# Extra warm-up matmuls on the Tensor engine around the last expert's hidden transpose, and a new operand for the warm-up helper

A Trainium2 kernel in raw Bass, reviewed for correctness before it was run.

## The reference

~~~python
import functools
import jax, jax.numpy as jnp
from jax import lax
import numpy as np
D_MODEL = 1024
BATCH = 1
SEQ = 512
DEPTH = 1
DEC_BATCH = 8
DEC_SEQ = 8
PAST_LEN = 2048
PAGE_SIZE = 128
A_GROUPS = ((128, 1), (512, 4), (2048, 16))
A_N_GROUPS = 3
A_HEADS = 8
A_HEAD_DIM = 64
A_WIDTH = A_HEADS * A_HEAD_DIM
A_STEPS = 128
A_BLOCK = 128
B_CHUNK = 128
B_GROUPS = 8
B_WIDTH = D_MODEL
B_GROUP_DIM = B_WIDTH // B_GROUPS
MOE_GROUPS = 4
MOE_EXPERTS_PER_GROUP = 4
MOE_EXPERTS = MOE_GROUPS * MOE_EXPERTS_PER_GROUP
MOE_TOP_K = 2
MOE_HIDDEN = 512
EPS = 1e-6
IN_COLS = 3 * A_N_GROUPS * A_WIDTH + 2 * B_WIDTH + 2 * D_MODEL
kernel_name = 'hybrid_dilated_attn_sgu_hmoe_step'
def alibi_slopes():
    n = A_N_GROUPS * A_HEADS
    e = jnp.arange(1, n + 1, dtype=jnp.float32)
    return jnp.exp2(-8.0 * e / n).reshape(A_N_GROUPS, A_HEADS)
def adaln(c, w, b, n):
    mod = jax.nn.silu(c) @ w + b
    return jnp.split(mod, n, axis=-1)
def rmsnorm_mod(x, gain, shift, scale):
    xf = x.astype(jnp.float32)
    y = xf * lax.rsqrt(jnp.mean(jnp.square(xf), axis=-1, keepdims=True) + EPS)
    y = y * gain.astype(jnp.float32) * (1.0 + scale[:, None, :].astype(jnp.float32)) + shift[:, None, :].astype(jnp.float32)
    return y.astype(x.dtype)
def layernorm(x, g, b):
    xf = x.astype(jnp.float32)
    mu = jnp.mean(xf, axis=-1, keepdims=True)
    var = jnp.mean(jnp.square(xf - mu), axis=-1, keepdims=True)
    return ((xf - mu) * lax.rsqrt(var + EPS) * g.astype(jnp.float32) + b.astype(jnp.float32)).astype(x.dtype)
def in_projection(h, w_in):
    z = h @ w_in
    b, s, _ = z.shape
    n_qkv = 3 * A_N_GROUPS * A_WIDTH
    qkv = z[..., :n_qkv].reshape(b, s, 3, A_N_GROUPS, A_HEADS, A_HEAD_DIM)
    o = n_qkv
    u = jax.nn.gelu(z[..., o:o + B_WIDTH])
    v = jax.nn.gelu(z[..., o + B_WIDTH:o + 2 * B_WIDTH])
    o = o + 2 * B_WIDTH
    ga = jax.nn.sigmoid(z[..., o:o + D_MODEL])
    gb = jax.nn.sigmoid(z[..., o + D_MODEL:o + 2 * D_MODEL])
    return qkv, u, v, ga, gb
def dilated_attn_prompt(q, k, v, dil, slopes):
    b, s, h, dh = q.shape
    n_steps = s // dil
    nb = -(-n_steps // A_BLOCK)
    pad = nb * A_BLOCK - n_steps
    def to_blocks(t):
        t = t.reshape(b, n_steps, dil, h, dh)
        t = jnp.pad(t, ((0, 0), (0, pad), (0, 0), (0, 0), (0, 0)))
        return t.reshape(b, nb, A_BLOCK, dil, h, dh)
    def with_prev(t):
        prev = jnp.pad(t[:, :-1], ((0, 0), (1, 0), (0, 0), (0, 0), (0, 0), (0, 0)))
        return jnp.concatenate([prev, t], axis=2)
    qb = to_blocks(q)
    kc = with_prev(to_blocks(k))
    vc = with_prev(to_blocks(v))
    scores = jnp.einsum('bnqrhd,bnkrhd->bnrhqk', qb, kc, preferred_element_type=jnp.float32) * (dh ** -0.5)
    qi = jnp.arange(A_BLOCK)[:, None]
    ki = jnp.arange(2 * A_BLOCK)[None, :]
    delta = qi + A_BLOCK - ki
    band = (delta >= 0) & (delta <= A_STEPS)
    has_prev = (jnp.arange(nb) > 0)[:, None, None] | (ki >= A_BLOCK)[None]
    valid = band[None] & has_prev
    dist = (delta * dil).astype(jnp.float32)
    scores = scores - slopes[:, None, None] * dist[None]
    scores = jnp.where(valid[None, :, None, None], scores, -jnp.inf)
    m = jnp.max(scores, axis=-1, keepdims=True)
    p = jnp.exp(scores - m)
    den = jnp.sum(p, axis=-1)
    o = jnp.einsum('bnrhqk,bnkrhd->bnqrhd', p, vc.astype(jnp.float32))
    den = jnp.transpose(den, (0, 1, 4, 2, 3))
    lse = jnp.transpose(m[..., 0], (0, 1, 4, 2, 3)) + jnp.log(den)
    o = o / den[..., None]
    o = o.reshape(b, nb * A_BLOCK, dil, h, dh)[:, :n_steps].reshape(b, s, h, dh)
    lse = lse.reshape(b, nb * A_BLOCK, dil, h)[:, :n_steps].reshape(b, s, h)
    return o, lse
def dilated_attn_sample(q, k_new, v_new, k_buf, v_buf, dil, slopes):
    buf, t, dh = k_buf.shape[1], q.shape[1], q.shape[-1]
    kc = jnp.concatenate([k_buf, k_new.astype(k_buf.dtype)], axis=1)
    vc = jnp.concatenate([v_buf, v_new.astype(v_buf.dtype)], axis=1)
    j = jnp.arange(A_STEPS + 1)
    idx = buf + jnp.arange(t)[:, None] - dil * j[None, :]
    valid = idx >= 0
    idx = jnp.maximum(idx, 0)
    kg = kc[:, idx]
    vg = vc[:, idx]
    scores = jnp.einsum('bthd,btjhd->bhtj', q, kg, preferred_element_type=jnp.float32) * (dh ** -0.5)
    scores = scores - slopes[:, None, None] * (dil * j).astype(jnp.float32)[None, None, :]
    scores = jnp.where(valid[None, None], scores, -jnp.inf)
    m = jnp.max(scores, axis=-1, keepdims=True)
    p = jnp.exp(scores - m)
    den = jnp.sum(p, axis=-1)
    o = jnp.einsum('bhtj,btjhd->bthd', p, vg.astype(jnp.float32)) / jnp.transpose(den, (0, 2, 1))[..., None]
    lse = jnp.transpose(m[..., 0] + jnp.log(den), (0, 2, 1))
    return o, lse
def combine_groups(outs, lses):
    w = jax.nn.softmax(jnp.stack(lses, axis=0), axis=0)
    return jnp.sum(w[..., None] * jnp.stack(outs, axis=0), axis=0)
def mixer_a_prompt(qkv, slopes):
    outs, lses, new_kv = [], [], []
    for g, (win, dil) in enumerate(A_GROUPS):
        q, k, v = qkv[:, :, 0, g], qkv[:, :, 1, g], qkv[:, :, 2, g]
        o, lse = dilated_attn_prompt(q, k, v, dil, slopes[g])
        outs.append(o)
        lses.append(lse)
        keep = min(win, q.shape[1])
        new_kv.append(jnp.stack([k[:, -keep:], v[:, -keep:]], axis=2))
    return combine_groups(outs, lses), new_kv
def mixer_a_sample(qkv, caches, slopes):
    outs, lses, new_kv = [], [], []
    for g, (win, dil) in enumerate(A_GROUPS):
        q, k, v = qkv[:, :, 0, g], qkv[:, :, 1, g], qkv[:, :, 2, g]
        kv_buf = caches[g]
        o, lse = dilated_attn_sample(q, k, v, kv_buf[:, :, 0], kv_buf[:, :, 1], dil, slopes[g])
        outs.append(o)
        lses.append(lse)
        new_kv.append(jnp.stack([k, v], axis=2))
    return combine_groups(outs, lses), new_kv
def spatial_gating(u, v, w_s, b_s):
    b, s, _ = v.shape
    cl = min(s, B_CHUNK)
    vb = v.reshape(b, s // cl, cl, B_GROUPS, B_GROUP_DIM)
    w = jnp.where(jnp.tril(jnp.ones((cl, cl), dtype=bool)), w_s[:, :cl, :cl], 0.0)
    mixed = jnp.einsum('gts,bnsgc->bntgc', w, vb) + jnp.transpose(b_s[:, :cl])[None, None, :, :, None]
    return u * mixed.reshape(b, s, B_WIDTH).astype(u.dtype)
def hier_moe(h, w_rg, b_rg, w_re, b_re, w_gate, w_up, w_down):
    b, s, d = h.shape
    x = h.reshape(b * s, d)
    g_logits = (x @ w_rg + b_rg).astype(jnp.float32)
    g_prob, g_idx = lax.top_k(jax.nn.softmax(g_logits, axis=-1), 1)
    e_logits = (jnp.einsum('nd,gde->nge', x, w_re) + b_re).astype(jnp.float32)
    e_logits = jnp.take_along_axis(e_logits, g_idx[:, :, None], axis=1)[:, 0]
    e_top, e_idx = lax.top_k(e_logits, MOE_TOP_K)
    weights = jax.nn.softmax(e_top, axis=-1) * g_prob
    expert = g_idx * MOE_EXPERTS_PER_GROUP + e_idx
    combine = jnp.einsum('nk,nke->ne', weights, jax.nn.one_hot(expert, MOE_EXPERTS, dtype=jnp.float32))
    hg = jnp.einsum('nd,edf->nef', x, w_gate)
    hu = jnp.einsum('nd,edf->nef', x, w_up)
    act = (jax.nn.silu(hg) * hu).astype(jnp.float32) * combine[:, :, None]
    y = jnp.einsum('nef,efd->nd', act.astype(x.dtype), w_down)
    return y.reshape(b, s, d)
def decoder_layer(x, c, attend, w_ada, b_ada, norm1_g, norm2_g, w_in, sgu_ln_g, sgu_ln_b, sgu_w, sgu_b,
                  w_pa, w_pb, w_o, w_rg, b_rg, w_re, b_re, w_gate, w_up, w_down):
    sh1, sc1, gt1, sh2, sc2, gt2 = adaln(c, w_ada, b_ada, 6)
    h = rmsnorm_mod(x, norm1_g, sh1, sc1)
    qkv, u, v, ga, gb = in_projection(h, w_in)
    o_a, new_kv = attend(qkv)
    vn = layernorm(v, sgu_ln_g, sgu_ln_b)
    o_b = spatial_gating(u, vn, sgu_w, sgu_b)
    b, s = x.shape[:2]
    pa = o_a.reshape(b, s, A_WIDTH).astype(x.dtype) @ w_pa
    pb = o_b @ w_pb
    x = x + gt1[:, None, :] * ((ga * pa + gb * pb) @ w_o)
    h = rmsnorm_mod(x, norm2_g, sh2, sc2)
    x = x + gt2[:, None, :] * hier_moe(h, w_rg, b_rg, w_re, b_re, w_gate, w_up, w_down)
    return x, new_kv, vn
def setup_inputs(seed: int = 0) -> dict:
    key = jax.random.key(seed)
    ks = iter(jax.random.split(key, 40))
    def nrm(shape, scale):
        return jax.random.normal(next(ks), shape, jnp.float32) * scale
    L, D = DEPTH, D_MODEL
    x_prompt = nrm((BATCH, SEQ, D), 1.0)
    x_sample = nrm((DEC_BATCH, DEC_SEQ, D), 1.0)
    cache_kv_w128 = nrm((L, DEC_BATCH, min(A_GROUPS[0][0], PAST_LEN), 2, A_HEADS, A_HEAD_DIM), 1.0)
    cache_kv_w512 = nrm((L, DEC_BATCH, min(A_GROUPS[1][0], PAST_LEN), 2, A_HEADS, A_HEAD_DIM), 1.0)
    cache_kv_w2048 = nrm((L, DEC_BATCH, min(A_GROUPS[2][0], PAST_LEN), 2, A_HEADS, A_HEAD_DIM), 1.0)
    c_prompt = nrm((BATCH, D), 1.0)
    c_sample = nrm((DEC_BATCH, D), 1.0)
    return {
        'x_prompt': x_prompt,
        'x_sample': x_sample,
        'cache_kv_w128': cache_kv_w128,
        'cache_kv_w512': cache_kv_w512,
        'cache_kv_w2048': cache_kv_w2048,
        'c_prompt': c_prompt,
        'c_sample': c_sample,
        'w_ada': nrm((L, D, 6 * D), 0.5 * D ** -0.5),
        'b_ada': nrm((L, 6 * D), 0.02),
        'norm1_g': 1.0 + nrm((L, D), 0.05),
        'norm2_g': 1.0 + nrm((L, D), 0.05),
        'w_in': nrm((L, D, IN_COLS), D ** -0.5),
        'sgu_ln_g': 1.0 + nrm((L, B_WIDTH), 0.05),
        'sgu_ln_b': nrm((L, B_WIDTH), 0.02),
        'sgu_w': jnp.tril(nrm((L, B_GROUPS, B_CHUNK, B_CHUNK), B_CHUNK ** -0.5)),
        'sgu_b': 1.0 + nrm((L, B_GROUPS, B_CHUNK), 0.1),
        'w_pa': nrm((L, A_WIDTH, D), A_WIDTH ** -0.5),
        'w_pb': nrm((L, B_WIDTH, D), B_WIDTH ** -0.5),
        'w_o': nrm((L, D, D), D ** -0.5),
        'w_route_group': nrm((L, D, MOE_GROUPS), D ** -0.5),
        'b_route_group': nrm((L, MOE_GROUPS), 0.01),
        'w_route_expert': nrm((L, MOE_GROUPS, D, MOE_EXPERTS_PER_GROUP), D ** -0.5),
        'b_route_expert': nrm((L, MOE_GROUPS, MOE_EXPERTS_PER_GROUP), 0.01),
        'w_gate': nrm((L, MOE_EXPERTS, D, MOE_HIDDEN), D ** -0.5),
        'w_up': nrm((L, MOE_EXPERTS, D, MOE_HIDDEN), D ** -0.5),
        'w_down': nrm((L, MOE_EXPERTS, MOE_HIDDEN, D), MOE_HIDDEN ** -0.5),
        'normf_g': 1.0 + nrm((D,), 0.05),
        'w_ada_final': nrm((D, 2 * D), 0.5 * D ** -0.5),
        'b_ada_final': nrm((2 * D,), 0.02),
    }
def reference(x_prompt, x_sample, cache_kv_w128, cache_kv_w512, cache_kv_w2048, c_prompt, c_sample,
              w_ada, b_ada, norm1_g, norm2_g, w_in, sgu_ln_g, sgu_ln_b, sgu_w, sgu_b, w_pa, w_pb, w_o,
              w_route_group, b_route_group, w_route_expert, b_route_expert, w_gate, w_up, w_down,
              normf_g, w_ada_final, b_ada_final):
    slopes = alibi_slopes()
    hp, hs = x_prompt, x_sample
    kv_p = ([], [], [])
    kv_s = ([], [], [])
    v_s = []
    for l in range(DEPTH):
        lw = (w_ada[l], b_ada[l], norm1_g[l], norm2_g[l], w_in[l], sgu_ln_g[l], sgu_ln_b[l], sgu_w[l], sgu_b[l],
              w_pa[l], w_pb[l], w_o[l], w_route_group[l], b_route_group[l], w_route_expert[l], b_route_expert[l],
              w_gate[l], w_up[l], w_down[l])
        attend_p = functools.partial(mixer_a_prompt, slopes=slopes)
        hp, new_p, _ = decoder_layer(hp, c_prompt, attend_p, *lw)
        attend_s = functools.partial(mixer_a_sample,
                                     caches=(cache_kv_w128[l], cache_kv_w512[l], cache_kv_w2048[l]),
                                     slopes=slopes)
        hs, new_s, vn_s = decoder_layer(hs, c_sample, attend_s, *lw)
        for g in range(A_N_GROUPS):
            kv_p[g].append(new_p[g])
            kv_s[g].append(new_s[g])
        v_s.append(vn_s)
    shp, scp = adaln(c_prompt, w_ada_final, b_ada_final, 2)
    y_prompt = rmsnorm_mod(hp, normf_g, shp, scp)
    shs, scs = adaln(c_sample, w_ada_final, b_ada_final, 2)
    y_sample = rmsnorm_mod(hs, normf_g, shs, scs)
    new_kv_w128_prompt = jnp.stack(kv_p[0], axis=0)
    new_kv_w512_prompt = jnp.stack(kv_p[1], axis=0)
    new_kv_w2048_prompt = jnp.stack(kv_p[2], axis=0)
    new_kv_w128_sample = jnp.stack(kv_s[0], axis=0)
    new_kv_w512_sample = jnp.stack(kv_s[1], axis=0)
    new_kv_w2048_sample = jnp.stack(kv_s[2], axis=0)
    new_sgu_v_sample = jnp.stack(v_s, axis=0)
    return (y_prompt, y_sample, new_kv_w128_prompt, new_kv_w512_prompt, new_kv_w2048_prompt,
            new_kv_w128_sample, new_kv_w512_sample, new_kv_w2048_sample, new_sgu_v_sample)
_drawn_inputs = setup_inputs
def setup_inputs(seed=0):
    import zlib
    import numpy as np
    out = dict(_drawn_inputs(seed))
    spreads = {}
    factors = {'cache_kv_w128': 5.943,
     'cache_kv_w512': 2.905,
     'norm2_g': 3.394,
     'sgu_ln_b': 2.753,
     'sgu_b': 4.274,
     'b_route_group': 8.0,
     'b_route_expert': 8.0,
     'cache_kv_w2048': 4.329}
    for name, (base, spread) in spreads.items():
        noise = np.random.default_rng([zlib.crc32(name.encode()), seed]).standard_normal(out[name].shape)
        drawn = base * np.exp(spread * noise) if base else spread * noise
        out[name] = __import__('jax').numpy.asarray(drawn.astype(out[name].dtype))
    for name, factor in factors.items():
        out[name] = (out[name] * factor).astype(out[name].dtype)
    return out
~~~

## The kernel before

This version passed the check below.

Parts that the change does not touch are left out, as marked.

~~~python
from contextlib import ExitStack
import numpy as np
import concourse.bass as bass
from concourse import mybir
F32 = mybir.dt.float32
F32R = mybir.dt.float32r
U32 = mybir.dt.uint32
ALU = mybir.AluOpType
ACT = mybir.ActivationFunctionType
AX = mybir.AxisListType
P = 128
D = 1024
KD = D // P
SEQ, NB, NT = 512, 8, 8
NS = NB * NT
TILES = 5
ROWS = [P] * 4 + [NS]
TOK = SEQ + NS
H, DH = 8, 64
AW = H * DH
DILS = (1, 4, 16)
WINS = (128, 512, 2048)
STEPS = 128
CH = 512
E_ALL, FF = 16, 512
CAP = 128
EROWS = 640
EPS = 1e-6
NEG = -1e30
SLOTS = 4
SLOT = 4096
HALF = SLOT // 2
NC_CLS = (1, 4, 8)
CLS0 = (0, 1, 5)
XT = 13
KEYS = STEPS + NT
KT_SLOTS = 10
QUADS = ((0, 1), (1, 5), (5, 9), (9, 13))
WORK = 14936
OW = AW + 16
def head_of(hp):
    return 2 * (hp % 4) + hp // 4
CST = {}
def const_layout():
    at = 0
    for name, width in (("ident", P), ("tril", P), ("before", P), ("ones", P), ("dmask", AW), ("seltok", NT),
                        ("selmod", P + NS), ("rep", NS), ("iota", P), ("ebase", 16),
                        ("blkt", NS), ("valid", TILES)):
# ... lines 49 to 51 left out
CONST_W = const_layout()
# ... lines 53 to 55 left out
def constants():
# ... lines 57 to 59 left out
    i = np.arange(P)
    put("ident", P, np.eye(P))
    put("tril", P, i[:, None] <= i[None, :])
    put("before", P, i[:, None] < i[None, :])
    put("ones", P, 1.0)
    r = np.arange(NS)
    row = sample_row(r // H, r % H)
    put("dmask", P, np.zeros((P, AW)))
    put("seltok", P, np.zeros((P, NT)))
    c[row, CST["dmask"][0]:CST["dmask"][1]] = (r % H)[:, None] == np.arange(AW)[None, :] // DH
    c[row, CST["seltok"][0]:CST["seltok"][1]] = (r // H)[:, None] == np.arange(NT)[None, :]
    sel = np.zeros((4, 32, P + NS))
# ... lines 72 to 153 left out
def build(nc, t, out):
    ctx = ExitStack()
    with ctx:
        def sem(name):
            return ctx.enter_context(nc.semaphore(name))
        def dram(name, shape, dt=F32):
            return nc.dram_tensor(name, shape, dt, kind="Internal").ap()
# ... lines 161 to 167 left out
        arena = ctx.enter_context(nc.sbuf_tensor("arena", [P, STAT0 + 672], F32))
        cst = ctx.enter_context(nc.sbuf_tensor("cst", [P, CONST_W], F32))
        kept, stat = arena[:, KEPT0:STAT0], arena[:, STAT0:STAT0 + 672]
        psum = ctx.enter_context(nc.psum_tensor("psum", [P, 8, CH], F32))
        def c_(name, rows=P):
            a, b = CST[name]
            return cst[0:rows, a:b]
# ... lines 175 to 229 left out
        KT = at(MIX0, KT_SLOTS, 4, KEYS)
# ... lines 231 to 239 left out
        sga = at(WK0 + 7168, TILES, D)
        x1 = sga
        mixT, mixT_lo = hT, hT_lo
        gt_tmp = at(WK0 + 14336, CH)
# ... lines 244 to 276 left out
        MOE_SLOTS = 6
# ... lines 278 to 295 left out
        KV_OUTS = [4, 4 + 10, 4 + 10 + 10]
# ... lines 297 to 347 left out
        mm = Ring([psum[:, b, :] for b in range(5)], mm_filled, mm_act, mm_dve)
        ada_bank = psum[:, 5, :]
        tp = Ring([psum[:, b, :] for b in (6, 7)], tp_filled, tp_act, tp_dve)
        tp.stage("c", 1, "dve")
# ... lines 352 to 364 left out
        GT = [(g, i, [i - 1, i] if g == 0 and i else [i]) for g in range(3) for i in range(4)]
# ... lines 366 to 379 left out
        PT_AT = 11
        KT_USER = ["act", "dve"] * 6 + ["act"]
# ... lines 382 to 402 left out
        Z_ORDER = [z for i in range(TILES + 2) for z in ([(i, 0)] if i < TILES else []) + ([(i - 2, 1)] if i >= 2 else [])]
# ... lines 404 to 417 left out
        ADA_COLS = 4 * CH
        ada = [(w_ada, t["b_ada"][0], G) for G in range(3)] + [(w_adaf, t["b_ada_final"], 0)]
        QKV = 3 * 3 * AW
# ... lines 421 to 428 left out
        def put_chunks(name, last, w, js, between=None):
            for j, pair_ in zip(js, last):
                for m, h in zip(pair_, halves(w, j)):
                    put(name, [m], h)
                    split[-1] = True
                    if between is not None:
                        put_ada(between, 1)
# ... lines 436 to 480 left out
        N_SLOTS = len(stream)
# ... lines 482 to 486 left out
        LEADS = [(name, j, half) for name in sorted(S0, key=lambda a: S0[a][0]) for j in range(len(S0[name]) // 2)
# ... lines 488 to 496 left out
        PAIRS = E_ALL // 2
# ... lines 498 to 517 left out
        def wait_keys_read(eng, n):
            b, x = divmod(n, XT)
            quad = [x < x1_ for _, x1_ in QUADS].index(True)
            if quad == 3:
                eng.wait_ge(mm_filled, mm.first[f"ss{b}"] + 1)
# ... lines 523 to 533 left out
        def _(sp):
# ... lines 535 to 568 left out
            GATE_READ, UP_READ, DOWN_READ = (gate_read, gate_filled), (up_read, up_filled), (y0_filled, y1_filled)
# ... lines 570 to 581 left out
        def _(pool):
# ... lines 583 to 687 left out
            mm.wait_emptied(pool, mm.first["pa"] + 9)
            pool.dma_start(x1[:, 0:4, :], t["x_prompt"][0].rearrange("(i p) d -> p i d", p=P)).then_inc(x1_in, 16)
            pool.dma_start(x1[0:NS, 4, :], t["x_sample"].rearrange("b t d -> (b t) d")).then_inc(x1_in, 16)
            for i in range(TILES):
                pool.wait_ge(h2_done, i + 1)
# ... lines 693 to 753 left out
            for i in range(TILES):
                pool.wait_ge(y_done, i + 1)
                dst = out["y_prompt"][i * P:(i + 1) * P, :] if i < 4 else out["y_sample"]
                pool.dma_start(dst, x1[0:ROWS[i], i, :]).then_inc(y_final, 16)
            pool.wait_ge(y_final, 16 * TILES)
        @block.tensor
        def _(pe):
# ... lines 761 to 763 left out
            def transposes(first, u, n, pieces):
                tp.wait_empty(pe, first + u)
                bank = tp.bank(first + u)
                for k, a in enumerate(pieces):
                    ins = nc.tensor.transpose(bank[0:a.shape[-1], k * n:k * n + a.shape[0]], a,
                                              c_("ident", a.shape[0])[:, 0:a.shape[0]])
                ins.then_inc(tp_filled, 1)
            def half_wait(n):
# ... lines 772 to 779 left out
            def ada_step(G, k):
# ... lines 781 to 785 left out
                for j in range(4):
                    ins = nc.tensor.matmul(ada_bank[32 * j:32 * j + 32, :], cT[:, k, :], w[:, j, :],
                                           start=(k == 0), stop=(k == KD - 1))
                ins.then_inc(ada_read, 1)
# ... lines 790 to 838 left out
            def spread_rows(rows):
                pe.wait_ge(ada_out, 1)
                for s in range(2):
                    w = (P, NS)[s]
                    for j in range(4):
                        m = mm.first[f"shift{s}"] + j
                        mm.wait_empty(pe, m)
                        r = slice(32 * j, 32 * j + 9)
                        nc.tensor.matmul(mm.bank(m)[0:w, :], c_("selmod")[r, s * P:s * P + w], rows[r, :],
                                         start=True, stop=True).then_inc(mm_filled, 1)
            pe.wait_ge(const_in, 16)
            pe.wait_ge(silu_done, 1)
# ... lines 851 to 855 left out
            H_PARTS = (hT, hT_lo)
# ... lines 857 to 864 left out
            tp.wait_empty(pe, m)
            nc.tensor.matmul(tp.bank(m)[0:NS, 0:NS], c_("rep", NT), sguT[0:NT, :, 0:NT], start=True, stop=True)
            nc.tensor.matmul(tp.bank(m)[0:NS, NS:NS + H], c_("rep", NT), sgubT[0:NT, :],
                             start=True, stop=True).then_inc(tp_filled, 1)
            project("u", H_PARTS, 0, ahead=(("u", 0, h4_raw), ("u", 1, h4_raw)), at_=(1, 2))
            project("u", H_PARTS, 1, ahead=(("u", 1, h4_raw), None))
            tp.wait_emptied(pe, tp.first["rep"])
            for i in range(TILES):
                pe.wait_ge(vn_done, i + 1)
                for half in range(2):
                    m = mm.first["sgu"] + 2 * i + half
                    mm.wait_empty(pe, m)
                    for k in range(4):
                        g = 4 * half + k
                        n = ROWS[i]
                        ins = nc.tensor.matmul(mm.bank(m)[0:n, k * P:(k + 1) * P],
                                               (sguT[:, g, :] if i < 4 else sguTs[0:NS, g, :]),
                                               mix[0:n, i, g * P:(g + 1) * P], start=True, stop=True)
                    ins.then_inc(mm_filled, 1)
            project("gb", H_PARTS, 0, ahead=(None, ("gb", 1, h4_raw)), at_=(4, 4))
# ... lines 885 to 894 left out
            def tile_scores(g, i, keys):
                for kk, kt in enumerate(keys):
                    for par in range(2):
                        m = mm.first[f"s{g}{i}"] + 2 * kk + par
                        mm.wait_empty(pe, m)
                        for j in range(4):
                            ins = nc.tensor.matmul(mm.bank(m)[:, j * P:(j + 1) * P],
                                                   qT[64 * par:64 * par + 64, j, i * P:(i + 1) * P],
                                                   kT[64 * par:64 * par + 64, j, kt * P:(kt + 1) * P],
                                                   start=True, stop=True)
                        ins.then_inc(mm_filled, 1)
            def tile_values(g, i, keys):
# ... lines 907 to 958 left out
            def turn_exponentials(b):
# ... lines 960 to 963 left out
                for g in range(3):
                    nc.tensor.transpose(bank[:, g * P:(g + 1) * P], ssc[:, b % 2, g, 0:P], c_("ident"))
                pe.wait_ge(pn_ready, b + 1)
                nc.tensor.transpose(bank[0:3 * NT, 3 * P:4 * P], pnew, c_("ident")).then_inc(tp_filled, 1)
            def quad_scores(b, quad):
                m = mm.first[f"ss{b}"]
# ... lines 970 to 996 left out
            def attend(b):
# ... lines 998 to 1002 left out
                def values(x):
# ... lines 1004 to 1006 left out
                    return slot(n).rearrange("p (k n) -> p k n", n=AW)[:, x - (CLS0[2] if x >= CLS0[2] else 0), :]
                nc.tensor.matmul(so, pT01[:, 0, :], values(0), start=True, stop=False)
                pe.wait_ge(vnew_in[b % 2], 48 * (b // 2 + 1))
                nc.tensor.matmul(so, pTn[0:3 * NT, :], vnew[0:3 * NT, b % 2, :], start=False, stop=False)
# ... lines 1011 to 1016 left out
            def gather_heads(b):
# ... lines 1018 to 1020 left out
                for j in range(4):
                    ins = nc.tensor.matmul(tp.bank(u)[:, j * NT:(j + 1) * NT], om[:, j * P:(j + 1) * P],
                                           c_("seltok"), start=True, stop=True)
                ins.then_inc(tp_filled, 1)
            for b in range(NB + 2):
# ... lines 1026 to 1032 left out
                    samples_product("ga0", 0, h4_raw, 1)
                    project("ga0", H_PARTS, 0)
                    turn_exponentials(NB - 1)
                if 1 <= b <= NB:
                    attend(b - 1)
                if b == NB:
                    for half in range(2):
                        samples_product("ga1", 0, h4_raw, half)
                if 1 <= b <= 4:
                    pe.wait_ge(oc_done, b)
                    transposes(tp.first[f"o{b - 1}"], 0, P, [oin[:, b - 1, k * P:(k + 1) * P] for k in range(4)])
            project("ga1", H_PARTS, 0)
            slot_wait(S0["pa"][0])
            tp.wait_emptied(pe, tp.first[f"ot{NB - 1}"])
            wpa = slot(S0["pa"][0]).rearrange("p (j n) -> p j n", j=4)
            pe.wait_ge(shift_in, 32)
            transposes(tp.first["shift"], 0, 9, [shift9[:, k * P:(k + 1) * P] for k in range(KD)])
            for c in range(2):
                if c == 1:
                    u = tp.first["shift"] + 1
                    pe.wait_ge(rt_in, 16 * 7)
                    tp.wait_emptied(pe, u - 1)
                    tp.wait_empty(pe, u)
                    for k in range(KD):
                        ins = nc.tensor.matmul(tp.bank(u)[0:9, 0:20], shiftT[:, k, :], wrt[:, k, 0:20],
                                               start=(k == 0), stop=(k == KD - 1))
                    ins.then_inc(tp_filled, 1)
                for i in range(TILES):
                    m = mm.first["pa"] + TILES * c + i
                    mm.wait_empty(pe, m)
                    for j in range(4):
                        if i < 4:
                            ins = nc.tensor.matmul(mm.bank(m), oT[:, j, i * P:(i + 1) * P],
                                                   wpa[:, j, c * CH:(c + 1) * CH], start=(j == 0), stop=(j == 3))
                        else:
                            for out_, cols in quarters(m):
                                ins = nc.tensor.matmul(out_, oT[:, j, SEQ:TOK], wpa[:, j, c * CH:(c + 1) * CH][:, cols],
                                                       start=(j == 0), stop=(j == 3))
                    ins.then_inc(mm_filled, 1)
            u = tp.first["shift"] + 2
            tp.wait_emptied(pe, u - 1)
            tp.wait_empty(pe, u)
            nc.tensor.matmul(tp.bank(u)[:, 0:20], c_("selmod", 9)[:, 0:P], shift_lg9, start=True, stop=True)
            nc.tensor.matmul(tp.bank(u)[0:NS, 20:40], c_("selmod", 9)[:, P:P + NS], shift_lg9, start=True, stop=True
                             ).then_inc(tp_filled, 1)
            turn_and_project("mix", mix, "wo", (mixT, mixT_lo),
                             lambda i: mm.wait_emptied(pe, mm.first["pa"] + TILES + i))
            def turn_z(i, half):
                pe.wait_ge(z_done[half], i + 1)
                transposes(tp.first["z"], Z_ORDER.index((i, half)), ROWS[i],
                           [hrow[0:ROWS[i], i, (4 * half + k) * P:(4 * half + k + 1) * P] for k in range(4)])
            def routed(i):
                n, bank = ROWS[i], ada_bank
                tp.wait_emptied(pe, tp.first["z"] + Z_ORDER.index((i, 1)))
                if i:
                    mm.wait_empty(pe, mm.first["lgT"] + i - 1)
                    bank = mm.bank(mm.first["lgT"] + i - 1)
                for step in range(2):
                    for j in range(4):
                        z = zT[:, 4 * step + j, i * P:i * P + n] if i < 4 else zT_s[:, 4 * step + j, :]
                        ins = nc.tensor.matmul(bank[32 * j:32 * j + 32, 0:n], wrt[:, 4 * step + j, :], z,
                                               start=(step == 0), stop=(step == 1))
                ins.then_inc(mm_filled if i else lgT_filled, 1)
            def folded(i):
                m = mm.first["rt"]
                if i:
                    mm.wait_emptied(pe, mm.first["lgT"] + i - 1)
                else:
                    pe.wait_ge(lgT_out, 1)
                    mm.wait_empty(pe, m)
                ins = nc.tensor.matmul(mm.bank(m)[:, 20 * i:20 * i + 20], lgT[:, i * P:(i + 1) * P], fold,
                                       start=True, stop=True)
                if i == TILES - 1:
                    ins.then_inc(mm_filled, 1)
            for i in range(TILES):
                half_product("wo", (mixT, mixT_lo), 1, 0, 0, i)
            for i in range(TILES):
                turn_z(i, 0)
                half_product("wo", (mixT, mixT_lo), 1, 0, 1, i)
                if i >= 2:
                    turn_z(i - 2, 1)
                if i == 3:
                    routed(0)
            turn_z(3, 1)
            routed(1)
            routed(2)
            turn_z(4, 1)
            routed(3)
            for i in range(3):
                folded(i)
            routed(4)
            folded(3)
            folded(4)
            def keep_warm(count):
                for _ in range(count):
                    nc.tensor.matmul(ada_bank, c_("ident"), x1[:, 0, 0:CH], start=True, stop=True)
            keep_warm(6)
            m = tp.first["pos"]
            pe.wait_ge(mask_done, 1)
            tp.wait_empty(pe, m)
            nc.tensor.matmul(tp.bank(m)[:, 0:80], c_("before"), mask.rearrange("p i e -> p (i e)"), start=True, stop=False)
            pe.wait_ge(before_done, 1)
            nc.tensor.matmul(tp.bank(m)[:, 0:80], c_("ones"), earlier[:, 0:TILES, :].rearrange("p i e -> p (i e)"),
                             start=False, stop=True)
            nc.tensor.matmul(tp.bank(m)[:, 80:96], c_("ones"), earlier[:, TILES, :], start=True, stop=True
                             ).then_inc(tp_filled, 1)
            mm.wait_emptied(pe, len(mm.users) - 1)
            keep_warm(2)
            for e in range(3):
                pe.wait_ge(hot_done, e + 1)
                for i in range(TILES):
                    ins = nc.tensor.matmul(psum[:, 2 + e, 0:1], hot[e][0:ROWS[i], i, :], tok_left[0:ROWS[i], i:i + 1],
                                           start=(i == 0), stop=(i == TILES - 1))
                ins.then_inc(hot_filled, 1)
            keep_warm(3)
            rounds = rounds_of(pe)
            X, GATE, UP, AT, Y = (psum[:, 0, :], psum[:, 1, :]), psum[:, 2, :], psum[:, 3, :], psum[:, 4, :], (
                psum[:, 5, :], psum[:, 6, :])
            ident = c_("ident")
            mm.wait_emptied(pe, len(mm.users) - 1)
            tp.wait_emptied(pe, len(tp.users) - 1)
            def turn_tokens(par, n, it, c):
                if c == 0:
                    pe.wait_ge(xg_in[par], it * 16 + 16)
                if not isinstance(n, int) or n > 0:
                    pe.wait_ge(x_lo, n * 2 + c - 1)
                for k in range(4):
                    ins = nc.tensor.transpose(X[c][:, k * P:(k + 1) * P],
                                              xg[:, par, (4 * c + k) * P:(4 * c + k + 1) * P], ident)
                ins.then_inc(x_filled, 1)
            def hidden(par, bank, at_, h, split_to, done):
                pe.wait_ge(e_lo, split_to)
                _, w_hi, w_lo = expert_half(at_ + h)
                for k in range(4):
                    three_passes(bank, xgT[:, par, 4 * h + k, :], xgT_lo[:, par, 4 * h + k, :], w_hi[:, k, :],
                                 w_lo[:, k, :], h == 0 and k == 0, h == 1 and k == 3)
                tally(done)
            def turn_hidden(done):
                pe.wait_ge(ac_done, done)
                for k in range(4):
                    ins = nc.tensor.transpose(AT[:, k * P:(k + 1) * P], ac[:, k * P:(k + 1) * P], ident)
                ins.then_inc(at_filled, 1)
            def down(done, split_to):
                pe.wait_ge(at_lo, done)
                for c in range(2):
                    pe.wait_ge(e_lo, split_to + c)
                    pe.wait_ge((y0_out, y1_out)[c], done)
                    _, w_hi, w_lo = expert_half(4 + c)
                    for k in range(4):
                        three_passes(Y[c], acT[:, k, :], acT_lo[:, k, :], w_hi[:, k, :], w_lo[:, k, :], k == 0, k == 3)
                    tally((y0_filled, y1_filled)[c])
            prime(pe, 1, up_read, up_filled, y0_filled, y1_filled)
            for c in range(2):
                turn_tokens(0, 0, 0, c)
            keep_warm(1)
            pe.wait_ge(x_lo, 1)
            hidden(0, GATE, 0, 0, 7, gate_read)
            pe.wait_ge(x_lo, 2)
            hidden(0, GATE, 0, 1, 8, gate_filled)
            def expert(n, par, after):
                for c in range(2):
                    turn_tokens(1 - par, n + 1, after, c)
                hidden(par, UP, 2, 0, n * 6 + 9, up_read)
                hidden(par, UP, 2, 1, n * 6 + 10, up_filled)
                pe.wait_ge(x_lo, n * 2 + 4)
                pe.wait_ge(sg_done, n + 1)
                hidden(1 - par, GATE, 0, 0, n * 6 + 11, gate_read)
                turn_hidden(n + 1)
                hidden(1 - par, GATE, 0, 1, n * 6 + 12, gate_filled)
                down(n + 1, n * 6 + 13)
            expert(0, 0, 0)
            with pe.Fori(0, rounds * PAIRS - 1) as it:
                expert(it * 2 + 1, 1, it + 1)
                expert(it * 2 + 2, 0, it + 1)
            last = rounds * E_ALL
            hidden(1, UP, 2, 0, last * 6 + 3, up_read)
            hidden(1, UP, 2, 1, last * 6 + 4, up_filled)
            turn_hidden(last)
            down(last, last * 6 + 5)
        @block.scalar
        def _(act):
            steps = [0]
            def own(ins):
                steps[0] += 1
                ins.then_inc(act_step, 1)
                act.wait_ge(act_step, steps[0])
            def empty_samples(m, dst, func, scale=1.0):
                mm.wait_filled(act, m)
                for src, cols in quarters(m):
                    ins = nc.scalar.activation(dst[:, cols], src, func, scale=scale)
                ins.then_inc(mm.done(m), 1)
            def empty(ring, m, dst, n, func, scale=1.0, cols=CH, src=None):
                ring.wait_filled(act, m)
                nc.scalar.activation(dst, ring.bank(m)[0:n, 0:cols] if src is None else src, func,
                                     scale=scale).then_inc(ring.done(m), 1)
            parted = [0]
            def split_to(last):
                for n in range(parted[0], min(last + 1, N_SLOTS)):
                    if split[n]:
                        raw, hi, _ = half_slot(n)
                        act.wait_ge(slot_in[n % SLOTS], slot_total[n])
                        nc.scalar.activation(hi, raw, ACT.Copy).then_inc(hi_done, 1)
                    parted[0] = n + 1
            def turn_hi(first, u, n, dst):
                tp.wait_filled(act, first + u)
                nc.scalar.activation(dst, tp.bank(first + u)[:, 0:4 * n].rearrange("p (k n) -> p k n", k=4),
                                     ACT.Copy).then_inc(turned_hi, 1)
            def turn_in(first, u, n, dst):
                m = first + u
                empty(tp, m, dst, P, ACT.Copy, src=tp.bank(m)[:, 0:4 * n].rearrange("p (k n) -> p k n", k=4))
            key_copy = copy_keys(tp, KT, kTs, wait_keys_read)
            act.wait_ge(c_in, 32)
            nc.scalar.activation(crow[0:9, :], crow[0:9, :], ACT.Silu).then_inc(silu_done, 1)
            act.wait_ge(x_in, 32)
            act.wait_ge(stat_set, 1)
            for i in range(TILES):
                n = ROWS[i]
                if i:
                    act.wait_ge(sq_done, i)
                nc.scalar.activation(junk1[0:n, :], x0[0:n, i, :], ACT.Square,
                                     accum_out=ss[0:n, i:i + 1]).then_inc(sq_done, 1)
            act.wait_ge(var_done, 1)
            nc.scalar.activation(rs, rs, ACT.Sqrt).then_inc(sqrt_done, 1)
            for s in range(2):
                w = (P, NS)[s]
                for j in range(2):
                    m = mm.first[f"shift{s}"] + j
                    empty(mm, m, mod[0:w, 0, s, j * CH:(j + 1) * CH], w, ACT.Copy)
            split_to(S0["v"][3])
            for i in range(TILES):
                for half in range(2):
                    if i < 4:
                        turn_hi(tp.first["h"], 2 * i + half, P, hT[:, 4 * half:4 * half + 4, i * P:(i + 1) * P])
                    else:
                        turn_hi(tp.first["h"], 2 * i + half, NS, h4_raw[:, 4 * half:4 * half + 4, :])
                        turn_hi(tp.first["h"], 2 * i + half, NS, h4[:, 4 * half:4 * half + 4, :])
            def empty_tiles(name, j, dst, func, cols, scale=1.0):
                for i in tile_order(name, j):
                    n = ROWS[i]
                    if i == 4 and paired(name, j):
                        empty_samples(bank_of(name, j, 4), dst[0:NS, 4, cols], func, scale)
                    else:
                        empty(mm, bank_of(name, j, i), dst[0:n, i, cols], n, func, scale)
            for j in range(2):
                split_to(S0["v"][3] + 2 * j)
                empty_tiles("v", j, mix, ACT.Gelu_apprx_tanh, slice(j * CH, (j + 1) * CH))
            split_to(S0["u"][3])
            act.wait_ge(lnvar, 1)
            nc.scalar.activation(lnr, lnr, ACT.Sqrt).then_inc(lnsqrt, 1)
            for j in range(2):
                split_to(S0["u"][3] + 2 * j)
                empty_tiles("u", j, x0, ACT.Gelu_apprx_tanh, slice(j * CH, (j + 1) * CH))
            act.wait_ge(vout, 16)
            for j in range(2):
                split_to(S0["gb"][3] + 2 * j)
                empty_tiles("gb", j, mix, ACT.Sigmoid, slice(j * CH, (j + 1) * CH))
                if j == 0:
                    for i in range(4):
                        for half in range(2):
                            turn_hi(tp.first["ob"], 2 * i + half, P, obT[:, 4 * half:4 * half + 4, i * P:(i + 1) * P])
                    for half in range(2):
                        turn_in(tp.first["ob4"], half, NS, ob4_raw[:, 4 * half:4 * half + 4, :])
            split_to(S0["q0"][1])
            def copy_q(g):
                empty_samples(bank_of(f"q{g}", 0, 4), qn[0:NS, 4, :], ACT.Copy, scale=DH ** -0.5)
                for i in range(4):
                    if i == 1:
                        split_to(S0[f"k{g}"][0])
                    empty(mm, bank_of(f"q{g}", 0, i), qn[:, i, :], P, ACT.Copy, scale=DH ** -0.5)
            def exponentials(g, i, keys):
                nk, sc = len(keys), scs[i % 2]
                act.wait_ge(scored, 4 * g + i + 1)
                for hp in range(H):
                    ins = nc.scalar.activation(sc[:, hp, 0:nk * P], sc[:, hp, 0:nk * P], ACT.Exp,
# ... lines 1307 to 1379 left out
            for i in range(TILES):
                n = ROWS[i]
                act.wait_ge(z_done[0], i + 1)
                if i:
                    act.wait_ge(sqa, i)
                nc.scalar.activation(junk[0:n, 0:CH], x1[0:n, i, 0:CH], ACT.Square,
                                     accum_out=ssa[0:n, i:i + 1]).then_inc(sqa, 1)
            def turned_z(i, half):
# ... lines 1388 to 1390 left out
            def root(i):
                n = ROWS[i]
                act.wait_ge(x1_done, i + 1)
                nc.scalar.activation(junk[0:n, CH:D], x1[0:n, i, CH:D], ACT.Square,
                                     accum_out=ssb[0:n, i:i + 1]).then_inc(sq2, 1)
                act.wait_ge(var2, 1)
# ... lines 1397 to 1399 left out
            def logits_out(i):
# ... lines 1401 to 1403 left out
                else:
                    act.wait_ge(lgT_filled, 1)
                    nc.scalar.activation(dst, ada_bank[:, 0:P], ACT.Copy).then_inc(lgT_out, 1)
            for i in range(TILES):
                turned_z(i, 0)
# ... lines 1409 to 1458 left out
            def expert(n, par, after, first=False):
# ... lines 1460 to 1472 left out
                result(par, n + 1, after)
            expert(0, 0, 1, first=True)
            with act.Fori(0, rounds * PAIRS - 1) as it:
                expert(it * 2 + 1, 1, it + 1)
# ... lines 1477 to 1482 left out
            for i in range(TILES + 1):
# ... lines 1484 to 1488 left out
                if i:
                    n = ROWS[i - 1]
                    act.wait_ge(x2_done, i)
                    if i > 1:
                        act.wait_ge(sq3, i - 1)
                    nc.scalar.activation(junk_end[0:n, :], x1[0:n, i - 1, :], ACT.Square,
                                         accum_out=ss[0:n, i - 1:i]).then_inc(sq3, 1)
                    act.wait_ge(var3, i)
                    nc.scalar.activation(rs[0:n, i - 1:i], rs[0:n, i - 1:i], ACT.Sqrt).then_inc(sqrt3, 1)
        @block.vector
        def _(dve):
# ... lines 1500 to 1504 left out
            V = nc.vector
# ... lines 1506 to 1535 left out
            dve.wait_ge(ada_read, KD)
            V.tensor_tensor(modrow, ada_bank, modbias, ALU.add).then_inc(ada_out, 1)
            dve.wait_ge(gain_in, 16)
            for s in range(2):
# ... lines 1540 to 1559 left out
            for half in range(2):
                m = tp.first["sgu"] + half
                tp.wait_filled(dve, m)
                V.tensor_tensor(sguT[:, 4 * half:4 * half + 4, :], tp.bank(m)[:, :].rearrange("p (g n) -> p g n", g=4),
                                c_("tril").unsqueeze(1).to_broadcast([P, 4, P]), ALU.mult).then_inc(tp_dve, 1)
            m = tp.first["sgu"] + 2
            tp.wait_filled(dve, m)
# ... lines 1567 to 1582 left out
            V.tensor_tensor(sguTs[0:NS].rearrange("p g (b t) -> p g b t", b=NB),
                            tp.bank(m)[0:NS, 0:NS].rearrange("p (g t) -> p g t", g=H).unsqueeze(2).to_broadcast([NS, H, NB, NT]),
                            c_("blkt", NS).rearrange("p (b t) -> p b t", b=NB).unsqueeze(1).to_broadcast([NS, H, NB, NT]),
                            ALU.mult).then_inc(tp_dve, 1)
            dve.wait_ge(lnsqrt, 1)
# ... lines 1588 to 1626 left out
            def add_bias(g, i, keys):
# ... lines 1628 to 1639 left out
                V.tensor_reduce(oe[:, i % 2, AW:AW + H], sc[:, :, 0:nk * P], AX.X, ALU.max,
                                negate=True).then_inc(scored, 1)
            def copy_out(g, i):
                m = mm.first[f"o{g}{i}"]
                mm.wait_filled(dve, m)
                V.tensor_copy(oe[:, i % 2, 0:AW], mm.bank(m)[:, :]).then_inc(mm_dve, 1)
            def ada_rows(G):
# ... lines 1647 to 1649 left out
                dve.wait_ge(ada_read, KD * (G + 1))
                V.tensor_tensor(row_a, ada_bank, rowbias[:, (G - 1) % 2, :], ALU.add).then_inc(ada_out, 1)
            split_to(S0["k0"][0])
            dve.wait_ge(mix_out, 16 * TILES)
# ... lines 1654 to 1729 left out
            for b in range(NB + 1):
                if b == NB:
                    split_to(S0["ga0"][1])
                if b < NB:
# ... lines 1734 to 1747 left out
                    nm = snm[:, b % 2, :]
                    own(V.tensor_reduce(nm, ssc[:, b % 2, :, :], AX.X, ALU.max, negate=True))
                    own(V.tensor_reduce(smin[:, 0:1], nm, AX.X, ALU.min))
                    V.tensor_scalar(sf[:, b % 2, :], nm, smin[:, 0:1], None, ALU.subtract).then_inc(s_max, 1)
# ... lines 1752 to 1771 left out
                if b >= 1:
# ... lines 1773 to 1775 left out
                    if c:
                        tp.wait_filled(dve, tp.first[f"ot{c - 1}"])
                    V.tensor_tensor(om, mm.bank(m), c_("dmask"), ALU.mult).then_inc(mm_dve, 1)
                if b == 0:
                    dve.wait_ge(oin_in, 48)
# ... lines 1781 to 1819 left out
            own(V.tensor_scalar(tok_left, tok_left, -1.0, float(TOK), ALU.mult, ALU.add))
            own(V.tensor_tensor(fold, c_("ident")[:, 0:20], c_("ident")[:, 32:52], ALU.add))
            own(V.tensor_tensor(fold, fold, c_("ident")[:, 64:84], ALU.add))
            own(V.tensor_tensor(fold, fold, c_("ident")[:, 96:116], ALU.add))
            def second_norm(i):
                n, s = ROWS[i], i // 4
# ... lines 1826 to 1830 left out
            for j in range(2):
# ... lines 1832 to 1835 left out
                for i in range(TILES):
                    n, s = ROWS[i], i // 4
                    m = mm.first["wo"] + TILES * j + i
                    x = x1[0:n, i, j * CH:(j + 1) * CH]
                    mm.wait_filled(dve, m)
                    V.tensor_tensor(gt_tmp[0:n, :], mm.bank(m)[0:n, :], mod[0:n, 2, s, j * CH:(j + 1) * CH],
# ... lines 1842 to 1860 left out
            own(V.tensor_tensor(lg, lg, shift_lg, ALU.add))
            iota4 = c_("iota")[:, 0:4].unsqueeze(1).to_broadcast([P, TILES, 4])
            def wide(a):
                return a.unsqueeze(2).to_broadcast([P, TILES, 4])
# ... lines 1865 to 1882 left out
            own(V.tensor_tensor(eq4, on_1, on_2, ALU.add))
            own(V.tensor_tensor(eq4, eq4, wide(c_("valid")), ALU.mult))
            experts_of(eq4, mask).then_inc(mask_done, 1)
            dve.wait_ge(mask_done, 1)
# ... lines 1887 to 1899 left out
            def compared(e):
                for i in range(TILES):
                    ins = V.tensor_scalar(hot[e][:, i, :], c_("iota"), 1.0, nth[:, i, e:e + 1], ALU.add, ALU.is_equal)
                ins.then_inc(hot_done, 1)
            def slots_of(e):
# ... lines 1905 to 1915 left out
            own(V.tensor_tensor(place, tp.bank(m)[:, 0:80].rearrange("p (i e) -> p i e", e=16),
                                c_("ebase").unsqueeze(1).to_broadcast([P, TILES, 16]), ALU.add))
            own(V.tensor_reduce(rounds_f, tp.bank(m)[:, 80:96], AX.X, ALU.max))
            own(V.tensor_scalar(sc5, c_("iota")[:, 0:TILES], float(CAP), rounds_f, ALU.mult, ALU.is_lt))
            own(V.tensor_reduce(rounds_f, sc5, AX.X, ALU.add))
            own(V.tensor_scalar(rounds_f, rounds_f, 1.0, None, ALU.max))
# ... lines 1922 to 1977 left out
            def add_experts(i):
                n, s = ROWS[i], i // 4
                y1, y2 = yg[0:n, i, 0, :], yg[0:n, i, 1, :]
                x = x1[0:n, i, :]
                dve.wait_ge(y1_scaled, i + 1)
                own(V.scalar_tensor_tensor(out=y1, in0=y2, scalar=w2[0:n, i:i + 1], in1=y1, op0=ALU.mult, op1=ALU.add))
# ... lines 1984 to 1987 left out
            def last_norm(i):
                n, s = ROWS[i], i // 4
                x = x1[0:n, i, :]
                dve.wait_ge(sqrt3, i + 1)
                own(V.reciprocal(rs[0:n, i:i + 1], rs[0:n, i:i + 1]))
# ... lines 1993 to 2003 left out
_INS = ["x_prompt", "x_sample", "cache_kv_w128", "cache_kv_w512", "cache_kv_w2048", "c_prompt", "c_sample", "w_ada",
# ... lines 2005 to 2007 left out
_OUTS = [(1, SEQ, D), (NB, NT, D)] + [(1, 1, min(w, SEQ), 2, H, DH) for w in WINS] + [(1, NB, NT, 2, H, DH)] * 3 + [
    (1, NB, NT, D)]
def kernel(**inputs):
# ... lines 2011 to 2019 left out
    for name, a in given.items():
        arrays[f"in_{name}_dram"] = a
        t[name] = nc.dram_tensor(f"in_{name}_dram", a.shape, _mybir.dt.from_np(a.dtype), kind="ExternalInput").ap()
    outs = [nc.dram_tensor(f"out_{i}_dram", s, _mybir.dt.float32, kind="ExternalOutput").ap() for i, s in enumerate(_OUTS)]
# ... lines 2024 to 2031 left out
~~~

## The change

The clock of the Tensor engine falls back when the array idles, and in the tail after the expert loop the engine waits for the last gated hidden state and for its split transpose. The change fills those two waits with dummy matmuls from `keep_warm`, so that the last down projection runs at the full clock. The helper now streams the constant `dmask` table instead of a piece of `x1`, so the dummy work does not depend on live activations. Its product goes to `ada_bank`, and nobody reads it.

~~~diff
--- before.py
+++ after.py
@@ -1124,9 +1124,9 @@
             folded(3)
             folded(4)
             def keep_warm(count):
                 for _ in range(count):
-                    nc.tensor.matmul(ada_bank, c_("ident"), x1[:, 0, 0:CH], start=True, stop=True)
+                    nc.tensor.matmul(ada_bank, c_("ident"), c_("dmask"), start=True, stop=True)
             keep_warm(6)
             m = tp.first["pos"]
             pe.wait_ge(mask_done, 1)
             tp.wait_empty(pe, m)
@@ -1206,9 +1206,11 @@
                 expert(it * 2 + 2, 0, it + 1)
             last = rounds * E_ALL
             hidden(1, UP, 2, 0, last * 6 + 3, up_read)
             hidden(1, UP, 2, 1, last * 6 + 4, up_filled)
+            keep_warm(6)
             turn_hidden(last)
+            keep_warm(7)
             down(last, last * 6 + 5)
         @block.scalar
         def _(act):
             steps = [0]
~~~

## The check

The check is the build for the chip, then a run in the instruction-level simulator with its race detector on. The run must end, and the outputs must be finite and agree with the reference within bounds. The ways it can end:

A. it passes
B. a data race: two accesses to the same memory (SBUF, PSUM or DRAM) that nothing orders, a PSUM bank conflict among them
C. a semaphore race: a wait that different increments can meet, or an increment or clear that is not ordered with a wait and can change what the wait sees
D. deadlock or hang: instructions wait on each other for ever, whether the build finds the cycle, the simulator stops, or the run times out
E. NaN or inf turns up in an output or on the way
F. wrong values: finite, but they differ from the reference by more than the check allows
G. a read of memory that was never written or still holds another tile's data, or an access out of bounds
H. the build refuses the kernel: no space, an operand or instruction that the hardware rules do not allow, or a check of the builder such as low-precision accumulation
I. the chip stops the program with an error

## The review, before the run

**Bank written by the new matmuls.** This is the riskiest place. `keep_warm` writes `ada_bank`, and `ada_bank = psum[:, 5, :]`. In the expert phase `Y` is `(psum[:, 5, :], psum[:, 6, :])`, so the dummy target is `Y[0]`. The earlier calls, up to the `keep_warm(1)` before the first expert, run before any down projection has filled that bank. The two new calls run after the loop, when the bank carries live results.

**Counts.** `down(done, ...)` guards its first write with `pe.wait_ge((y0_out, y1_out)[c], done)`. The first call is `down(1, ...)`, so `y0_out` must start one ahead. Waiting for `done` then means that the previous expert's `Y[0]` has been emptied.

The loop's last trip has it = rounds·8−2, so its second expert is n = last−2 and it calls `down(last − 1, ...)`. That fills bank 5 for expert last−2. The emptying of that fill is what `y0_out >= last` certifies. The Tensor engine makes this wait only inside `down(last, ...)`, after both new calls. Its last `y0_out` wait before `keep_warm(6)` is for last−1, which covers expert last−3 only.

**Other edges that might order it.** Between that fill and `keep_warm(6)` the engine waits only for `e_lo` at last·6+3 and last·6+4, in the two `hidden(1, UP, ...)` calls. These report the split of the last expert's up weights. That split needs the new weights and the release of the old up halves, not the emptying of `Y[0]`.

A chain exists only if the splitting engines reach those halves after `result(...)` of expert last−2 in program order. Those bodies are left out. A pipelined schedule would split the next up half while the down projection still runs, which is before the result is emptied.

In time the gap is long: the second down half and two up halves, 36 matmuls, lie between. The reader has probably finished, so values would survive. A detector that asks for an ordering edge would still report the PSUM read against the dummy write.

`keep_warm(7)` follows `ac_done >= last`, which adds an edge from the gating product. It still precedes `at_lo` and `y0_out`, and it cannot repair the first six writes.

**Values.** `down` opens each group with `k == 0` as the start of its first pass, so the dummy product is overwritten. The Trainium skill's PSUM page says that a `first_mm` matmul clears a whole bank over the quadrants it writes. The UP group in bank 2 is closed and AT is in bank 3, so no open group loses its bits.

**Operand.** `c_("dmask")` is [128, 512] fp32, and `put("dmask", P, np.zeros((P, AW)))` fills all rows before the ones are set. The output is [128, 512], one bank. The table arrives under `pe.wait_ge(const_in, 16)`, and no visible line writes `cst` later. This is safe, and it also removes a read of `x1`.

**Semaphores.** `keep_warm` increments nothing and waits for nothing. No tally changes and no wait becomes harder to meet, so a deadlock is unlikely.

**Same-engine order.** Dummy writes followed by `down` writes on one bank are both Tensor engine matmuls in program order, as with the existing repeated dummies.

**Build and numerics.** It is the same fp32 matmul form as before, with ident as the stationary operand. All products are finite.

**Least trust.** The `keep_warm(6)` before `turn_hidden(last)`: it writes `Y[0]` ahead of the wait that protects that bank. A `pe.wait_ge(y0_out, last)` before it, or another free bank, would close the doubt. It passes only if the omitted split order happens to supply the edge.

Chances: A 0.37, B 0.56, C 0.01, D 0.01, E 0.01, F 0.02, G 0.01, H 0.005, I 0.005.

Forecast: B.

## The result

The version failed with a data race.

~~~text
PsumBankConflict: PSUM bank conflict (core 0): PE WRITE(psum) and the earlier Activation READ(psum) both use PSUM bank 5, partitions 0-31, and nothing orders them: the earlier instruction is Activation instruction #699 and engine PE is only synchronized with Activation instructions through #698. Two engines may not access one 2048-byte PSUM bank within the same 32-partition quadrant at the same time, reads included and whether or not their bytes overlap (here partitions 0-127 on Activation and 0-127 on PE): the bank is one single-ported RAM per partition and the hardware does not arbitrate. On trn2 the NEFF runs to completion and NRT reports TRAINIUM_NC_ERROR_TYPE_PSUM_COLLISION (NRT_EXEC_COMPLETED_WITH_ERR, code 1004), a colliding read can return corrupted data and a colliding Activation or DVE write is mostly dropped; measured for every pairing of a PE write, an Activation read or write and a DVE read or write in one block, clean across quadrants and across banks. Order the two with a semaphore wait, or put them on different banks. (neuron-cc's scheduler fences such pairs, in a pass concourse does not run; Tile serializes the accesses to each PSUM bank.)
Prior Instruction I-7854 : ACT Activation wait:S[y0_filled]>=R[Activation_tmp_7842] out=[dt.float32@arena_set+26624:[[51704, 128], [1, 512]]] in=[dt.float32@psum_set+2560:[[4096, 128], [1, 512]], 0, 1, 0] func=ActivationFunctionType.Copy  update:S[y0_out]++1
Current Instruction I-6736 :  PE Matmult out=[dt.float32@psum_set+2560:[[4096, 128], [1, 512]]] in=[dt.float32@cst_set+512:[[1501, 128], [1, 512]], dt.float32@cst_set:[[1501, 128], [1, 128]]] start_tensor_calc=True stop_tensor_calc=True tile_size=(128, 128) tile_position=(0, 0) 
~~~

## The repair

A later version passed the same check. Against the failing version:

~~~diff
--- before.py
+++ after.py
@@ -1117,21 +1117,21 @@
             routed(1)
             routed(2)
             turn_z(4, 1)
             routed(3)
             for i in range(3):
                 folded(i)
             routed(4)
             folded(3)
             folded(4)
-            def keep_warm(count):
+            def keep_warm(count, bank=ada_bank):
                 for _ in range(count):
-                    nc.tensor.matmul(ada_bank, c_("ident"), c_("dmask"), start=True, stop=True)
+                    nc.tensor.matmul(bank, c_("ident"), c_("dmask"), start=True, stop=True)
             keep_warm(6)
             m = tp.first["pos"]
             pe.wait_ge(mask_done, 1)
             tp.wait_empty(pe, m)
             nc.tensor.matmul(tp.bank(m)[:, 0:80], c_("before"), mask.rearrange("p i e -> p (i e)"), start=True, stop=False)
             pe.wait_ge(before_done, 1)
             nc.tensor.matmul(tp.bank(m)[:, 0:80], c_("ones"), earlier[:, 0:TILES, :].rearrange("p i e -> p (i e)"),
                              start=False, stop=True)
             nc.tensor.matmul(tp.bank(m)[:, 80:96], c_("ones"), earlier[:, TILES, :], start=True, stop=True
@@ -1201,21 +1201,21 @@
                 hidden(1 - par, GATE, 0, 1, n * 6 + 12, gate_filled)
                 down(n + 1, n * 6 + 13)
             expert(0, 0, 0)
             with pe.Fori(0, rounds * PAIRS - 1) as it:
                 expert(it * 2 + 1, 1, it + 1)
                 expert(it * 2 + 2, 0, it + 1)
             last = rounds * E_ALL
             hidden(1, UP, 2, 0, last * 6 + 3, up_read)
             hidden(1, UP, 2, 1, last * 6 + 4, up_filled)
-            keep_warm(6)
+            keep_warm(6, psum[:, 7, :])
             turn_hidden(last)
-            keep_warm(7)
+            keep_warm(7, psum[:, 7, :])
             down(last, last * 6 + 5)
         @block.scalar
         def _(act):
             steps = [0]
             def own(ins):
                 steps[0] += 1
                 ins.then_inc(act_step, 1)
                 act.wait_ge(act_step, steps[0])
             def empty_samples(m, dst, func, scale=1.0):
~~~

## Which parts matter

Each of these was run through the same check:

- only the part of the repair at lines 1126 to 1128 (from `def keep_warm(count):`) of the failing version: failed with a data race, as before

## Why

**The fault.** The two new calls after the loop, `keep_warm(6)` and `keep_warm(7)`, write `ada_bank`, which is `psum[:, 5, :]`. In the expert phase the same bank is `Y[0]`, because `Y` is `(psum[:, 5, :], psum[:, 6, :])`. `keep_warm` contains no wait.

`Y[0]` is protected inside `down`, by `pe.wait_ge((y0_out, y1_out)[c], done)`. The first call is `down(1, ...)`, before any fill has been emptied, so the count must start one ahead. Hence `y0_out >= done` means that fill `done - 1` has been emptied.

`Fori(0, rounds * PAIRS - 1)` ends with it = 8·rounds − 2. Its second expert is n = it·2 + 2 = last − 2, and it calls `down(last - 1, ...)`. That call waits for `y0_out >= last - 1`, which covers the emptying of fill last − 2, and then makes fill last − 1.

The emptying of fill last − 1 raises `y0_out` to `last`. The Tensor engine waits for that only in `down(last, ...)`, after both new calls. The other waits shown between that fill of `Y[0]` and `keep_warm(6)` are those on `e_lo` and on `y1_out >= last - 1` in the second half of `down(last - 1, ...)`, and those on `e_lo` in the two `hidden(1, UP, ...)` calls.

**The message.** The current instruction is a PE matmul into `psum_set+2560`, which is 5·512 fp32. It streams `cst_set+512` over a stationary `cst_set`. Four 128-column tables precede `dmask`, so this is a dummy product. The prior instruction is a ScalarE copy out of the same bank, which waits on `y0_filled` and updates `y0_out`. PE is synchronized through Activation #698, and the read is #699, so every earlier Activation instruction is ordered and this emptying is not.

The report does not say which of the dummy matmuls I-6736 is. By order it should be the first of the six, since no wait stands between them; this is inferred. It fits the count that the read belongs to fill last − 1. Which wait carries the edge to #698 is not shown. The schedules of the splitting engines and of `result` are left out.

**The earlier calls.** All of them run before `down(1, ...)`. The last earlier ScalarE read of `ada_bank` that is shown raises `lgT_out`, and `folded(0)` waits for it. The version before the change passed with those calls.

**The repair.** `keep_warm(6, psum[:, 7, :])` and `keep_warm(7, psum[:, 7, :])` move the dummy output to bank 7. The line that assigns the expert-phase banks names only 0 to 6. Bank 7 belonged to the `tp` ring, whose users `tp.wait_emptied(pe, len(tp.users) - 1)` drains before the experts start. In the code shown no other engine uses the bank after that, and the check passed, so this cures the race and does not merely hide it.

The new signature alone failed as before, because its default is still `ada_bank`. The two call lines do the work and need the signature to accept a bank. The calls without the signature were not run.

The `dmask` operand survives into the passing version and has nothing to do with the failure. A `pe.wait_ge(y0_out, last)` before `keep_warm(6)` should also supply the edge; not run.

## On a chip

Yes, possibly, depending on timing. The Trainium skill's PSUM page states that a TensorE write and a ScalarE read of one bank and quadrant at the same time raise a collision error, with status 1004, and mostly give the reader wrong data. Nothing shown tells whether the two overlap here: the second half of the down projection and two up halves lie between the fill and the dummy write, so the copy may well have finished by then, but only by time.

## The review in hindsight

The forecast was right, in letter and in cause. The deciding step was to put two names for one bank side by side, "so the dummy target is `Y[0]`", and then to count that the last `y0_out` wait before `keep_warm(6)` "is for last−1, which covers expert last−3 only". The report's ScalarE read that updates `y0_out`, one instruction past the last ordered one, is that uncovered emptying.

The review left open that the omitted split order might supply the edge. The tool closed this: synchronization reaches #698 and the read is #699.

There are two slips. The review says that between the fill and `keep_warm(6)` the engine "waits only for `e_lo`" in the two up halves. The second half of `down(last - 1, ...)` also waits for `e_lo` and for `y1_out >= last - 1`; the report shows that none of these waits brings the missing edge. The review also says "The UP group in bank 2 is closed and AT is in bank 3". The assignment `X, GATE, UP, AT, Y` puts GATE in bank 2, UP in bank 3 and AT in bank 4. The conclusion stands, because none of these is bank 5, but a bank map should be read off the line with care. It proposed a wait or another free bank without naming one; reading the same line to its end shows that bank 7 is not named there.

## What to carry to other kernels

When a call to a scratch or warm-up helper is added at a new place, list every name its output bank has there, since an idle bank in one phase can be a live accumulator in the next. A product that nobody reads is still a PSUM write, and it needs an edge after the latest access to that bank within the same 32-partition quadrant by any other engine, reads and writes alike, as the next access there by another engine needs one after it. Count which emptying the latest wait really covers: a guard inside the next real writer does not protect a dummy write placed before it. Adding a bank parameter that defaults to the old bank cures nothing until the calls pass a free bank, as the run of the signature alone shows.
